# A change to a kernel

A Trainium2 kernel in raw Bass. Each change is traced through the code before it is run; then its result is given, and at the end why.

## The inputs

From the reference program:

~~~python
D_MODEL = 1024
BATCH = 1
SEQ = 512
DEPTH = 2
CHUNK = 64
Q_BLOCK = 128
EPS = 1e-6
ROPE_THETA = 10000.0
CONV_DIM = D_MODEL
CONV_W = 3
SSD_HEADS = 16
SSD_HEAD_DIM = 64
SSD_DIM = SSD_HEADS * SSD_HEAD_DIM
SSD_GROUPS = 2
SSD_STATE = 64
SSD_CONV_W = 4
SSD_CONV_DIM = SSD_DIM + 2 * SSD_GROUPS * SSD_STATE
IN_EVEN = 3 * CONV_DIM + SSD_DIM + SSD_CONV_DIM + SSD_HEADS
MIX_EVEN = CONV_DIM + SSD_DIM
DIFF_HEADS = 8
DIFF_HEAD_DIM = 64
D_FF = 2816
N_EXPERTS = 8
TOP_K = 2
MOE_BLOCK = 128
N_EVEN = (DEPTH + 1) // 2
N_ODD = DEPTH // 2
kernel_name = "hybrid_conv_ssd_diffattn_moe_trunk"
~~~

The reference program's inputs, by name, type and shape:

~~~text
x: float32 [1, 512, 1024]
even_norm_mix: float32 [1, 1024]
even_w_in: float32 [1, 1024, 5392]
even_conv_w: float32 [1, 3, 1024]
ssd_conv_w: float32 [1, 4, 1280]
ssd_conv_b: float32 [1, 1280]
ssd_dt_bias: float32 [1, 16]
ssd_a_log: float32 [1, 16]
ssd_d: float32 [1, 16]
ssd_norm_g: float32 [1, 1024]
even_w_out: float32 [1, 2048, 1024]
even_norm_ffn: float32 [1, 1024]
ffn_w_gate: float32 [1, 1024, 2816]
ffn_w_up: float32 [1, 1024, 2816]
ffn_w_down: float32 [1, 2816, 1024]
odd_norm_mix: float32 [1, 1024]
attn_w_qkv: float32 [1, 1024, 3072]
attn_q_norm: float32 [1, 64]
attn_k_norm: float32 [1, 64]
attn_lambda_q1: float32 [1, 64]
attn_lambda_k1: float32 [1, 64]
attn_lambda_q2: float32 [1, 64]
attn_lambda_k2: float32 [1, 64]
attn_sub_norm: float32 [1, 128]
attn_w_o: float32 [1, 1024, 1024]
odd_norm_ffn: float32 [1, 1024]
moe_w_router: float32 [1, 1024, 8]
moe_w_gate: float32 [1, 8, 1024, 2816]
moe_w_up: float32 [1, 8, 1024, 2816]
moe_w_down: float32 [1, 8, 2816, 1024]
~~~

## The kernel

This version passes the check below. Parts that the changes do not touch are left out, as marked.

~~~python
import math
import numpy as np
import concourse.bass as bass
from concourse import mybir
F32 = mybir.dt.float32
F32R = mybir.dt.float32r
I32 = mybir.dt.int32
U32 = mybir.dt.uint32
ALU = mybir.AluOpType
ACT = mybir.ActivationFunctionType
AX = mybir.AxisListType
P = 128
D = 1024
SEQ = 512
NT = SEQ // P
KD = D // P
EPS = 1e-6
SSD_HEADS, SSD_HD, SSD_N = 16, 64, 64
GROUP_HEADS = SSD_HEADS // 2
XBC_TILES = (D + 4 * SSD_N) // P
COL_CG, COL_HV, COL_Z, COL_XBC = D, 2 * D, 3 * D, 4 * D
COL_END = 4 * D + XBC_TILES * P + SSD_HEADS
HEADS, HD = 16, 64
# ... lines 24 to 30 stand in the diff
HALF_UNITS = (HALF_FT + 1) // 2
E = 8
CAP = 160
FREE = 132
SMALL = 3
WIDE = E - SMALL
WIDTHS = (CAP,) + (FREE,) * (WIDE - 1) + (P,) * SMALL
EXTRA = 7
MAXPASS = E + EXTRA
ROUNDS = FT // 2
WSLOTS = 4
S_CHUNKS = 6
S_RAW = 6
# ... lines 44 to 49 left out
AHEAD = 3
# ... lines 51 to 58 left out
U_QKV = U_FF + 2 * FF_HALF
U_WO = U_QKV + 24
N_UNITS = U_WO + 8
# ... lines 62 to 67 left out
def build_trunk(nc, t, y_dram, h_slots):
    base = (nc.sbuf_base + 63) // 64 * 64
    top = nc.sbuf_usable_end
    def place(name, shape, dtype, offset):
        n = int(np.prod(shape[1:])) * 4
        assert base + offset + n <= top, (name, base + offset + n - top)
        return nc.alloc_sbuf_tensor_at(name, shape, dtype, offset=base + offset), offset + n
    x_sb, o = place("x_sb", [P, NT, D], F32, 0)
    act_a_hi, o = place("act_a_hi", [P, KD, SEQ], F32R, o)
    act_a_lo, o_b = place("act_a_lo", [P, KD, SEQ], F32R, o)
    act_b_hi, o = place("act_b_hi", [P, KD, SEQ], F32R, o_b)
    act_b_lo, o = place("act_b_lo", [P, KD, SEQ], F32R, o)
# ... lines 80 to 83 left out
    htmp, o = place("htmp", [P, D], F32, o)
    ident, o = place("ident", [P, P], F32, o)
# ... lines 86 to 90 left out
    stat, o = place("stat", [P, 64], F32, o)
    scratch = o
    xbcT, o = place("xbcT", [P, XBC_TILES, SEQ], F32, scratch)
# ... lines 94 to 106 left out
    conv_acc, cg_sb = htmp[:, 0:SEQ], htmp[:, SEQ:2 * SEQ]
    o_xs = scratch + XBC_TILES * SEQ * 4 + NT * D * 4
    xbc_in, o2 = place("xbc_in", [P, 2, 516], F32, o_xs)
    xbc_acc, o2 = place("xbc_acc", [P, 2, SEQ], F32, o2)
    dt_rows, o2 = place("dt_rows", [P, SEQ], F32, o2)
    rows_sb, o2 = place("rows_sb", [P, P], F32, o2)
    htmp2, o2 = place("htmp2", [P, D], F32, scratch + XBC_TILES * SEQ * 4)
    htmp3, o2 = place("htmp3", [P, D], F32, scratch + 65536 - D * 4)
    normed = {0: (htmp, htmp2), 2: (htmp, htmp3), 3: (htmp, htmp3)}
    ff_hi, o = place("ff_hi", [P, HALF_FT, SEQ], F32R, scratch)
    ff_lo, o = place("ff_lo", [P, HALF_FT, SEQ], F32R, o)
    ff_gate, o = place("ff_gate", [P, 2, SEQ], F32, o)
    ff_val, o = place("ff_val", [P, 2, SEQ], F32, o)
    q_tok, o = place("q_tok", [P, NT, D], F32, scratch)
    k_tok, o = place("k_tok", [P, NT, D], F32, o)
    v_tok, o = place("v_tok", [P, NT, D], F32, o)
    trig, o = place("trig", [P, NT, 2, 32], F32, o)
    rot_c, o = place("rot_c", [P, 2, NT, HD], F32, o)
    rot_s, o = place("rot_s", [P, 2, NT, HD], F32, o)
    att_small, o = place("att_small", [P, 8 * HD], F32, o)
    head_ss, o = place("head_ss", [P, 64], F32, o)
    rot_tmp, o = place("rot_tmp", [P, SEQ], F32, o_b)
    rot_sum, o = place("rot_sum", [P, SEQ], F32, o)
# ... lines 130 to 139 stand in the diff
    sq_dump, _ = place("sq_dump", [P, D], F32, scratch)
    ps = nc.alloc_psum_tensor("ps", [P, 8, 512], F32)
    def tile_of(n, j):
        return NT - 1 - j if n == 4 else j
    def flat(ap):
        return ap.bitcast(F32)
    sems = {}
    def sem(name):
        sems[name] = nc.alloc_semaphore(name)
        return sems[name]
    unit_in = [sem(f"unit_in{i}") for i in range(RAW_SLOTS)]
    hi_done, lo_done, unit_used = sem("hi_done"), sem("lo_done"), sem("unit_used")
# ... lines 152 to 162 left out
    z_evac = sem("z_evac")
    cg_evac, cghv_ready, bg_used, ya_hi, ya_lo = (sem("cg_evac"), sem("cghv_ready"), sem("bg_used"),
                                                  sem("ya_hi"), sem("ya_lo"))
    xs_turned, ssd_small, seg_done = sem("xs_turned"), sem("ssd_small"), sem("seg_done")
    xs_evac, es_ready, seg_exp = sem("xs_evac"), sem("es_ready"), sem("seg_exp")
    dtri_ready, xdt_ready, xw_ready = sem("dtri_ready"), sem("xdt_ready"), sem("xw_ready")
    mix_ready, ssd_out, state_ready = sem("mix_ready"), sem("ssd_out"), sem("state_ready")
    dx_ready, y_evac, y_sq, y_rms = sem("dx_ready"), sem("y_evac"), sem("y_sq"), sem("y_rms")
    acc_evac, v_evac, v_rest = sem("acc_evac"), sem("v_evac"), sem("v_rest")
    ff_silu, ff_mul, ff_hi_done, ff_lo_done = sem("ff_silu"), sem("ff_mul"), sem("ff_hi_done"), sem("ff_lo_done")
    lam_exp, qk_sq, qk_rms, qk_ready = sem("lam_exp"), sem("qk_sq"), sem("qk_rms"), sem("qk_ready")
    qk_root = sem("qk_root")
# ... lines 175 to 182 stand in the diff
    def feature_unit(w, c):
        return w[:, c:c + P].rearrange("(k p) n -> p k n", p=P), (KD, P)
    def token_unit(w, k0, c, n=2):
        return w[k0 * P:(k0 + n) * P, c:c + 512].rearrange("(k p) n -> p k n", p=P), (n, 512)
    w_in, w_out = t["even_w_in"][0], t["even_w_out"][0]
    w_gate, w_up, w_down = t["ffn_w_gate"][0], t["ffn_w_up"][0], t["ffn_w_down"][0]
    w_qkv, w_o = t["attn_w_qkv"][0], t["attn_w_o"][0]
    units = [feature_unit(w_in, COL_XBC + P * f) for f in range(XBC_TILES)]
    units += [feature_unit(w_in, COL_END - P)]
    units += [token_unit(w_in, 2 * k, COL_Z + 512 * g) for g in range(2) for k in range(4)]
    units += [feature_unit(w_in, c + P * a) for a in range(KD) for c in (COL_CG, COL_HV, 0)]
    units += [token_unit(w_out, 2 * k, 512 * g) for g in range(2) for k in range(8)]
# ... lines 195 to 206 left out
    for s, at in enumerate((scratch, scratch + 24576, NT * D * 4 + 24576, NT * D * 4)):
        wg, o = place(f"w_gate{s}", [P, KD, 2 * P], F32, at)
# ... lines 209 to 214 left out
    w_router, o = place("w_router", [P, KD, E], F32, scratch + 57344)
# ... lines 216 to 219 left out
    assert o <= scratch + 65536
    moe_ss = rt[:, 0:16]
    iota_e, iota_w = rt[:, 272:280], rt[:, 280:296]
    def load_expert_round(sp, e, r, s):
        wg, wu, wd = w_slots[s]
        c = slice(2 * P * r, 2 * P * (r + 1))
# ... lines 226 to 228 left out
    def turn_h(pe, tt):
        pe.wait_ge(h_made, tt + 1)
        for half in range(2):
# ... lines 232 to 234 left out
            for j in range(4):
                c = (4 * half + j) * P
                mm = pe.transpose(ps[:, 4 + i % 4, j * P:(j + 1) * P], h_tok[:, tt, c:c + P], ident[:])
# ... lines 238 to 241 left out
    def _(sp):
# ... lines 243 to 264 left out
        for u in range(N_UNITS):
# ... lines 266 to 281 left out
            if u == U_FF + 2 * FF_HALF - 6:
                sp.wait_ge(ff_lo_done, FT)
                sp.dma_start(trig[:], t["rope"].rearrange("(t p) a c -> p t a c", p=P)).then_inc(att_in, 16)
                for i, name in enumerate(("attn_q_norm", "attn_k_norm", "attn_lambda_q1", "attn_lambda_k1",
                                          "attn_lambda_q2", "attn_lambda_k2")):
                    sp.dma_start(att_small[:, HD * i:HD * i + HD],
# ... lines 288 to 292 left out
    def _(pe):
# ... lines 294 to 351 left out
        def turn(n, tt, source):
            pe.wait_ge(h_ready, NT * n + tt + 1)
            for half in range(2):
# ... lines 355 to 358 left out
                for j in range(4):
                    c = (4 * half + j) * P
                    mm = pe.transpose(ps[:, bank, j * P:(j + 1) * P], source(tile_of(n, tt))[:, c:c + P], ident[:])
# ... lines 362 to 366 left out
        def first_features(n, u0, bank_free=None):
            for half in range(2):
                turned_parts(n, 2 * half + 1)
                cut = slice(256 * half, 256 * half + 256)
# ... lines 371 to 438 left out
        pe.transpose(ps[:, 0, 0:N_ROWS], rows_sb[0:N_ROWS, :], ident[0:N_ROWS, 0:N_ROWS]).then_inc(rows_turned, 1)
# ... lines 440 to 447 left out
        for tt in range(NT):
            mm = pe.transpose(ps[:, 5, tt * P:(tt + 1) * P], dt_rows[:, tt * P:(tt + 1) * P], ident[:])
# ... lines 450 to 454 left out
        def ssd_first(c):
            ts = slice(c * P, (c + 1) * P)
# ... lines 457 to 463 left out
            for f in range(KD):
                pe.transpose(ps[:, 4 + f // 4, (f % 4) * P:(f % 4 + 1) * P], xbcT[:, f, ts], ident[:])
            pe.transpose(ps[:, 3, 0:P], xbcT[:, KD, ts], ident[:]).then_inc(xs_turned, 1)
# ... lines 467 to 470 left out
            for g in range(2):
                r = slice(64 * g, 64 * g + 64)
# ... lines 473 to 484 left out
        def ssd_second(c):
            ts = slice(c * P, (c + 1) * P)
# ... lines 487 to 494 left out
            if c >= 1:
                for g in range(2):
                    r = slice(64 * g, 64 * g + 64)
                    mm = pe.matmul(ps[:, 6 + g, :], xbcT[r, KD + 1, ts], state[r, :], start=True, stop=True)
            if c < NT - 1:
                pe.wait_ge(es_ready, c + 1)
                for g in range(2):
                    r = slice(64 * g, 64 * g + 64)
# ... lines 503 to 566 left out
        for i, source in enumerate((q_tok, k_tok)):
            for pair in range(PAIRS):
                n = 8 * i + pair
                if n >= 4:
                    pe.wait_ge(qk_evac[n % 2], n // 2 - 1)
                for tt in range(NT):
                    mm = pe.transpose(ps[:, n % 4, tt * P:(tt + 1) * P],
                                      source[:, tt, pair * P:(pair + 1) * P], ident[:])
                mm.then_inc(qk_turned, 1)
        pe.wait_ge(qk_evac[0], 8)
        pe.wait_ge(qk_evac[1], 8)
        pe.wait_ge(v_evac, 6)
        pe.wait_ge(v_rest, 2)
        def heads_tile(tt):
# ... lines 581 to 592 stand in the diff
                    pe.matmul(ps[:, b, 0:w], qT[r, pair, i * P:(i + 1) * P], kT[r, pair, 0:w],
                              start=True, stop=False, skip_group_check=True)
# ... lines 595 to 616 stand in the diff
        pe.wait_ge(heads_evac, N)
        def turn_h_two():
            pe.wait_ge(acc_evac, 44)
            turn_h(pe, 0)
            turn_h(pe, 1)
        token_out_last(G_WO + 1, U_WO + 4, KD, of(act_b_hi, act_b_lo), turn_h_two)
    @block.scalar
    def _(act):
        made = [0]
        def high_parts(upto):
            while made[0] <= min(upto, N_UNITS - 1):
                u = made[0]
                act.wait_ge(unit_in[u % RAW_SLOTS], 16 * (u // RAW_SLOTS + 1))
                if u >= HL_SLOTS:
                    act.wait_ge(unit_used, u - HL_SLOTS + 1)
                act.activation(w_hi[:, u % HL_SLOTS, 0:size(u)], raw[:, u % RAW_SLOTS, 0:size(u)],
                               ACT.Copy).then_inc(hi_done, 1)
                made[0] += 1
        def after(u):
            high_parts(u + AHEAD)
            act.wait_ge(unit_used, u + 1)
        def root_mean_square(k, tt, dump):
            act.drain()
            act.activation(dump, x_sb[:, tt, :], ACT.Square, accum_out=stat[:, 8 * k + tt:8 * k + tt + 1])
            act.drain()
            act.activation(stat[:, 8 * k + 4 + tt:8 * k + 5 + tt], stat[:, 8 * k + tt:8 * k + tt + 1], ACT.Sqrt,
                           scale=1.0 / D, bias=stat[:, 60:61]).then_inc(rms_done, 1)
        def turned_high(n, hi, u0, scale=1.0, last_two=None):
            for tt in range(NT):
                if n == 0:
                    high_parts(tt)
                elif tt == 1:
                    high_parts(u0 + AHEAD)
                if last_two and tt == 2:
                    last_two()
                for half in range(2):
                    i = 8 * n + 2 * tt + half
                    act.wait_ge(turned, i + 1)
                    act.activation(hi[:, 4 * half:4 * half + 4, tile_of(n, tt) * P:(tile_of(n, tt) + 1) * P],
                                   ps[:, TURN_BANK[n] + (2 * tt + half) % 4, :].rearrange("p (a b) -> p a b", a=4),
                                   ACT.Copy, scale=scale).then_inc(hi_ev, 1)
        def load_root_table():
            act.activation(stat[:, 62:63], stat[:, 60:61], ACT.Sqrt)
# ... lines 660 to 666 left out
        def norm_by_tile(k, n, u0, tile_ready):
# ... lines 668 to 670 left out
            def high(tt):
                for half in range(2):
                    i = 8 * n + 2 * tt + half
                    act.wait_ge(turned, i + 1)
                    act.activation(act_a_hi[:, 4 * half:4 * half + 4, tt * P:(tt + 1) * P],
                                   ps[:, TURN_BANK[n] + i % 4, :].rearrange("p (a b) -> p a b", a=4),
                                   ACT.Copy).then_inc(hi_ev, 1)
# ... lines 678 to 690 left out
        for f in range(XBC_TILES + 1):
            if f < XBC_TILES:
# ... lines 693 to 695 left out
                act.activation(xbc_in[:, f % 2, 3:515], ps[:, f % 4, :], ACT.Copy).then_inc(xbc_evac, 1)
# ... lines 697 to 700 left out
        act.activation(dt_rows[:], ps[:, 4, :], ACT.Copy).then_inc(dt_evac, 1)
        for g in range(2):
            high_parts(U_Z + 4 * g + AHEAD)
# ... lines 704 to 709 left out
        act.activation(dts[:, 3, :], dts[:, 2, :], ACT.Exp, scale=-1.0)
        act.activation(small[:, 48:64], small[:, 16:32], ACT.Exp).then_inc(dt_exp, 1)
        def ssd_first(c):
# ... lines 713 to 716 left out
            act.activation(xs[:, 0:512], ps[:, 4, :], ACT.Copy)
            act.activation(xs[:, 512:1024], ps[:, 5, :], ACT.Copy)
            act.wait_ge(ssd_small, c + 1)
            act.activation(b_tok[:], ps[:, 3, 0:P], ACT.Copy).then_inc(xs_evac, 1)
# ... lines 721 to 723 left out
            act.activation(es[:], ps[:, 3, 128:176], ACT.Exp).then_inc(es_ready, 1)
# ... lines 725 to 728 left out
        def decays(c, h):
            act.wait_ge(seg_done, 4 * c + h + 1)
            act.activation(mix[:, 4 * h:4 * h + 4, :], ps[:, 6 + h % 2, :].rearrange("p (a b) -> p a b", a=4),
                           ACT.Exp).then_inc(seg_exp, 1)
        def ssd_second(c):
            act.wait_ge(y_evac, c + 1)
            for g in range(2):
                act.activation(xw[:, 512 * g:512 * g + 512], zs[:, c, 512 * g:512 * g + 512], ACT.Square,
                               accum_out=stat[:, 40 + 2 * c + g:41 + 2 * c + g])
            act.drain().then_inc(y_sq, 1)
        for a in range(KD):
# ... lines 740 to 742 left out
            act.activation(cg_sb, ps[:, 0, :], ACT.Copy).then_inc(cg_evac, 1)
            if a % 2:
                decays(a // 2, 2)
            high_parts(U_A + 3 * a + 2 + AHEAD)
# ... lines 747 to 750 left out
            act.activation(act_b_hi[:, a, :], conv_acc, ACT.Copy).then_inc(ya_hi, 1)
            if a == KD - 1:
                high_parts(U_OUT + 1 + AHEAD)
            (ssd_second if a % 2 else ssd_first)(a // 2)
        act.drain()
        act.activation(stat[:, 48:56], stat[:, 40:48], ACT.Sqrt, scale=2.0 / D,
                       bias=stat[:, 60:61]).then_inc(y_rms, 1)
# ... lines 758 to 761 left out
        for half in range(2):
            u0 = U_FF + half * FF_HALF
            for f in range(HALF_FT):
# ... lines 765 to 769 left out
                high_parts(u0 + 2 * f + 1 + AHEAD)
# ... lines 771 to 773 left out
                act.activation(ff_hi[:, f, :], ff_val[:, n % 2, :], ACT.Copy).then_inc(ff_hi_done, 1)
            high_parts(min(u0 + FF_HALF - 1 + AHEAD, U_QKV - 1))
# ... lines 776 to 778 left out
        act.activation(head_ss[:, 34:36], head_ss[:, 32:34], ACT.Exp).then_inc(lam_exp, 1)
        for g in range(6):
            for i in range(4):
                high_parts(U_QKV + 4 * g + i + AHEAD)
            act.wait_ge(unit_used, U_QKV + 4 * g + 4)
            if g < 4:
                for tt in range(NT):
# ... lines 786 to 790 left out
                    act.activation(head_ss[:, 8:16], head_ss[:, 0:8], ACT.Sqrt, scale=1.0 / HD,
                                   bias=stat[:, 60:61]).then_inc(qk_root, 1)
                    if tt in (1, 2):
                        high_parts(U_QKV + 4 * (g + 1) + AHEAD + tt - 1)
            else:
                for tt in range(NT if g == 4 else 2):
                    act.activation(v_tok[:, tt, 512 * (g - 4):512 * (g - 4) + 512], ps[:, 4 * (g % 2) + tt, :],
                                   ACT.Copy).then_inc(v_evac, 1)
            if g == 3:
                act.activation(stat[:, 62:63], stat[:, 60:61], ACT.Exp)
        for n in range(0, 16, 2):
            act.wait_ge(qk_turned, n + 1)
# ... lines 803 to 833 stand in the diff
        act.activation(head_ss[:, 32:40], head_ss[:, 0:8], ACT.Sqrt, scale=1.0 / P,
                       bias=stat[:, 60:61]).then_inc(o_rms, 1)
        turned_high(4, act_b_hi, U_WO, small[:, 63:64])
        high_parts(N_UNITS - 1)
        def moe_roots(tt):
            act.wait_ge(acc_evac, 45 + tt)
            act.drain()
            act.activation(sq_dump[:], x_sb[:, tt, :], ACT.Square, accum_out=moe_ss[:, tt:tt + 1])
            act.drain()
            act.activation(moe_ss[:, 4 + tt:5 + tt], moe_ss[:, tt:tt + 1], ACT.Sqrt, scale=1.0 / D,
                           bias=stat[:, 60:61]).then_inc(moe_rms, 1)
        def keep_hT(tt):
            for half in range(2):
                i = 2 * tt + half
                act.wait_ge(h_turned, i + 1)
                act.activation(hT[:, 4 * half:4 * half + 4, tt * P:(tt + 1) * P],
                               ps[:, 4 + i % 4, :].rearrange("p (a b) -> p a b", a=4), ACT.Copy).then_inc(hT_made, 1)
# ... lines 851 to 859 left out
    def _(pool):
        made = [0]
        def low_parts(upto):
            while made[0] <= min(upto, N_UNITS - 1):
                u = made[0]
                pool.wait_ge(hi_done, u + 1)
                pool.tensor_tensor(w_lo[:, u % HL_SLOTS, 0:size(u)], raw[:, u % RAW_SLOTS, 0:size(u)],
                                   flat(w_hi[:, u % HL_SLOTS, 0:size(u)]), ALU.subtract).then_inc(lo_done, 1)
                made[0] += 1
        pool.memset(ones[:], 1.0)
        pool.memset(ident[:], 0.0)
        pool.drain()
        pool.affine_select(ident[:], ident[:], [[-1, P]], ALU.not_equal, 1.0, base=0, channel_multiplier=1)
# ... lines 873 to 877 left out
        low_parts(U_A + AHEAD - 1)
# ... lines 879 to 908 left out
        for a in range(KD):
# ... lines 910 to 912 left out
            low_parts(U_A + 3 * a + 2 + AHEAD)
            pool.wait_ge(ya_hi, a + 1)
            pool.tensor_tensor(act_b_lo[:, a, :], conv_acc, flat(act_b_hi[:, a, :]),
                               ALU.subtract).then_inc(ya_lo, 1)
            (ssd_second if a % 2 else ssd_first)(a // 2)
        pool.iota(iota_e, [[1, 8]], base=0, channel_multiplier=0, allow_small_or_imprecise_dtypes=True)
        pool.iota(iota_w, [[1, 16]], base=0, channel_multiplier=0, allow_small_or_imprecise_dtypes=True)
        low_parts(U_FF + AHEAD - 1)
        for half in range(2):
            u0 = U_FF + half * FF_HALF
            for f in range(HALF_FT):
                n = half * HALF_FT + f
                low_parts(u0 + 2 * f + 1 + AHEAD)
                pool.wait_ge(ff_hi_done, n + 1)
# ... lines 927 to 932 stand in the diff
        def norm(k):
            n = (0, 2, 3)[k]
            dve.wait_ge(gain_in, 16 * (n + 1))
            for tt in range(NT):
                dve.wait_ge(rms_done, 4 * k + tt + 1)
                r = stat[:, 8 * k + 4 + tt:8 * k + 5 + tt]
                dve.reciprocal(r, r)
                dve.drain()
                if tt >= 2:
                    dve.wait_ge(turned, 8 * n + 2 * tt - 2)
                dve.scalar_tensor_tensor(normed[n][tt % 2][:], x_sb[:, tt, :], r, gain[:], ALU.mult,
                                         ALU.mult).then_inc(h_ready, 1)
# ... lines 945 to 950 left out
        def turned_low(n, tt, hi, lo, scale=1.0):
            cut = slice(tile_of(n, tt) * P, (tile_of(n, tt) + 1) * P)
            for half in range(2):
                dve.wait_ge(hi_ev, 8 * n + 2 * tt + half + 1)
                dve.scalar_tensor_tensor(lo[:, 4 * half:4 * half + 4, cut],
                                         ps[:, TURN_BANK[n] + (2 * tt + half) % 4, :].rearrange(
                                             "p (a b) -> p a b", a=4), scale, flat(hi[:, 4 * half:4 * half + 4, cut]),
                                         ALU.mult, ALU.subtract).then_inc(lo_ev, 1)
        def add_tile(g, tt, c0):
            xx = x_sb[:, tt, c0:c0 + 512]
            dve.tensor_tensor(xx, ps[:, 4 * (g % 2) + tt, :], xx, ALU.add).then_inc(acc_evac, 1)
        def norm_tile(k, n, tt):
            dve.wait_ge(rms_done, 4 * k + tt + 1)
            r = stat[:, 8 * k + 4 + tt:8 * k + 5 + tt]
# ... lines 965 to 990 left out
        def add_to_x(g, last_unit, c0):
            dve.wait_ge(unit_used, last_unit + 1)
            for tt in range(NT):
                xx = x_sb[:, tt, c0:c0 + 512]
                dve.tensor_tensor(xx, ps[:, 4 * (g % 2) + tt, :], xx, ALU.add).then_inc(acc_evac, 1)
        dve.memset(stat[:, 60:61], EPS)
# ... lines 997 to 1000 left out
        for f in range(XBC_TILES):
# ... lines 1002 to 1006 left out
            dve.tensor_scalar(acc, src[:, 0:512], w[0], col(R_SBIAS + f), ALU.mult, ALU.add)
            for j in range(1, 4):
                dve.drain()
                ins = dve.scalar_tensor_tensor(acc, src[:, j:j + 512], w[j], acc, ALU.mult, ALU.add)
# ... lines 1011 to 1014 left out
        dve.tensor_tensor(v3, ps[:, 5, :].rearrange("p (t c) -> p t c", t=NT)[:, :, P - 16:P],
                          small[:, 0:16].unsqueeze(1).to_broadcast([P, NT, 16]), ALU.add)
# ... lines 1017 to 1021 left out
        dve.tensor_scalar(r, u, 2.0, None, ALU.add)
# ... lines 1023 to 1030 left out
        for m in (15, 13, 11, 9, 7, 5, 3):
            dve.drain()
            dve.scalar_tensor_tensor(s, s, 1.0 / m, q, ALU.add, ALU.mult)
        dve.drain()
        dve.scalar_tensor_tensor(s, s, 1.0, r, ALU.add, ALU.mult)
# ... lines 1036 to 1038 left out
        dve.scalar_tensor_tensor(dts[:, 0, :], dts[:, 0, :], 0.0, s, ALU.max, ALU.add)
# ... lines 1040 to 1055 left out
        def ssd_second(c):
# ... lines 1057 to 1060 left out
            every = slice(0, P)
# ... lines 1062 to 1066 left out
            if c < NT - 1:
                if c == 0:
                    dve.tensor_copy(state[:], ps[:, 3, :]).then_inc(state_ready, 1)
                else:
                    for g in range(2):
                        r = slice(64 * g, 64 * g + 64)
                        dve.tensor_tensor(grouped(state[r, :]), grouped(state[r, :]), spread(r, 32 + 8 * g), ALU.mult)
                    dve.drain()
                    dve.tensor_tensor(state[:], ps[:, 3, :], state[:], ALU.add).then_inc(state_ready, 1)
            dve.wait_ge(dx_ready, c + 1)
            for g in range(2):
                dve.tensor_tensor(xw[:, 512 * g:512 * g + 512], ps[:, 4 + g, :], xw[:, 512 * g:512 * g + 512], ALU.add)
            dve.drain()
            if c >= 1:
                dve.tensor_tensor(xw[:], xw[:], xdt[:], ALU.add)
                dve.drain()
            dve.tensor_tensor(zs[:, c, :], zs[:, c, :], xw[:], ALU.mult).then_inc(y_evac, 1)
        for a in range(KD):
# ... lines 1085 to 1094 left out
            for j in (1, 2):
                dve.drain()
                dve.scalar_tensor_tensor(conv_acc, conv_in[:, j:j + 512], w[j], conv_acc, ALU.mult, ALU.add)
# ... lines 1098 to 1105 left out
        dve.reciprocal(stat[:, 48:56], stat[:, 48:56])
        dve.drain()
        for c in range(NT):
            for g in range(2):
                z = zs[:, c, 512 * g:512 * g + 512]
                ins = dve.scalar_tensor_tensor(z, z, stat[:, 48 + 2 * c + g:49 + 2 * c + g],
# ... lines 1112 to 1117 left out
        add_and_norm(1, G_OUT + 1, U_OUT + 15)
        for half in range(2):
            u0 = U_FF + half * FF_HALF
            for f in range(HALF_FT):
                n = half * HALF_FT + f
                dve.wait_ge(unit_used, u0 + 2 * f + 2)
                dve.wait_ge(ff_silu, n + 1)
                if n >= 2:
                    dve.wait_ge(ff_lo_done, n - 1)
                dve.tensor_tensor(ff_val[:, n % 2, :], ps[:, HID_BANK[half] + 2 * (n % 2) + 1, :], ff_gate[:, n % 2, :],
                                  ALU.mult).then_inc(ff_mul, 1)
            add_to_x(G_DOWN[half], u0 + 2 * HALF_FT + HALF_UNITS - 1, 0)
            if half == 0:
# ... lines 1131 to 1136 stand in the diff
            cos, sin = trig[:, :, 0, :], trig[:, :, 1, :]
            dve.tensor_tensor(rot_c[:, i, :, 0:32], cos, b1, ALU.mult)
            dve.tensor_tensor(rot_c[:, i, :, 32:64], cos, b2, ALU.mult)
            dve.scalar_tensor_tensor(rot_s[:, i, :, 0:32], sin, -1.0, b2, ALU.mult, ALU.mult)
            dve.tensor_tensor(rot_s[:, i, :, 32:64], sin, b1, ALU.mult)
        for m in range(2):
            a1, a2 = (att_small[:, HD * (2 + 2 * m + j):HD * (3 + 2 * m + j)] for j in (0, 1))
            dve.tensor_tensor(a1, a1, a2, ALU.mult)
            dve.drain()
            dve.reduce_sum(head_ss[:, 32 + m:33 + m], a1, AX.X)
        dve.drain().then_inc(lam_exp, 1)
        dve.wait_ge(lam_exp, 2)
        dve.tensor_tensor(head_ss[:, 36:37], head_ss[:, 35:36], head_ss[:, 34:35], ALU.subtract)
        dve.drain()
        dve.tensor_scalar(stat[:, 61:62], head_ss[:, 36:37], -LAMBDA_INIT, None, ALU.add)
# ... lines 1152 to 1158 stand in the diff
            for tt in range(NT):
                n = 4 * g + tt
                bank = ps[:, 4 * (g % 2) + tt, :].rearrange("p (h d) -> p h d", h=8)
                c3 = rot_c[:, i, tt, :].unsqueeze(1).to_broadcast([P, 8, HD])
                s3 = rot_s[:, i, tt, :]
                tmp, tot = (b[:].rearrange("p (h d) -> p h d", h=8) for b in (rot_tmp, rot_sum))
                dve.wait_ge(qk_sq, n + 1)
                dve.reduce_sum(head_ss[:, 0:8], sq_tmp[:].rearrange("p (h d) -> p h d", h=8),
                               AX.X).then_inc(qk_rms, 1)
                dve.tensor_tensor(tot, bank, c3, ALU.mult)
                dve.tensor_tensor(tmp[:, :, 0:32], bank[:, :, 32:64],
                                  s3[:, 0:32].unsqueeze(1).to_broadcast([P, 8, 32]), ALU.mult)
# ... lines 1171 to 1173 left out
                dve.tensor_tensor(tot, tot, tmp, ALU.add)
                dve.wait_ge(qk_root, n + 1)
                dve.reciprocal(head_ss[:, 16:24], head_ss[:, 8:16])
                dve.drain()
                dve.tensor_tensor(dst[:, tt, 512 * (g % 2):512 * (g % 2) + 512].rearrange("p (h d) -> p h d", h=8),
                                  tot, head_ss[:, 16:24].unsqueeze(2).to_broadcast([P, 8, HD]),
                                  ALU.mult).then_inc(qk_ready, 1)
                dve.drain()
        items = [(pair, i) for i in reversed(range(NT)) for pair in range(PAIRS)]
        N = len(items)
        dve.wait_ge(unit_used, U_QKV + 24)
        for tt in (2, 3):
            dve.tensor_copy(v_tok[:, tt, 512:1024], ps[:, 4 + tt, :]).then_inc(v_rest, 1)
        for n in range(1, 16, 2):
            dve.wait_ge(qk_turned, n + 1)
            dve.tensor_copy((qT, kT)[n // 8][:, n % 8, :], ps[:, n % 4, :]).then_inc(qk_evac[1], 1)
        dve.tensor_scalar(small[:, 63:64], small[:, 63:64], 1.0 - LAMBDA_INIT, None, ALU.mult)
        def heads_norm(j):
            tt = NT - 1 - j
            if j in (0, NT - 1):
                dve.wait_ge(o_rms, 1 + (j > 0))
                c = slice(40, 64) if j == 0 else slice(32, 40)
                dve.reciprocal(head_ss[:, c], head_ss[:, c])
                dve.drain()
            v = o_tok[:, tt, :].rearrange("p (h d) -> p h d", h=8)
            dve.tensor_tensor(v, v, head_ss[:, 32 + 8 * tt:40 + 8 * tt].unsqueeze(2).to_broadcast([P, 8, P]),
# ... lines 1200 to 1237 stand in the diff
        add_to_x(G_WO, U_WO + 3, 0)
        def moe_norm(tt):
            dve.wait_ge(moe_rms, tt + 1)
            r = moe_ss[:, 4 + tt:5 + tt]
            dve.reciprocal(r, r)
            dve.drain()
            dve.scalar_tensor_tensor(h_tok[:, tt, :], x_sb[:, tt, :], r, gain[:], ALU.mult,
                                     ALU.mult).then_inc(h_made, 1)
        dve.wait_ge(gain_in, 80)
        for tt in (0, 1):
            dve.wait_ge(tile_sum, 7 + tt)
            add_tile(G_WO + 1, tt, 512)
# ... lines 1250 to 1257 left out
    return dict(block=block, turn_h=turn_h, h_tok=h_tok, hT=hT, hT_made=hT_made, acc_evac=acc_evac, scratch=scratch, x_sb=x_sb, sem=sem, place=place, ps=ps, gain=gain, gain_in=gain_in, ident=ident, ones=ones,
                t_incl=t_incl, stat=stat, w_slots=w_slots, gate_in=gate_in, up_in=up_in, down_in=down_in, moe_in=moe_in, w_router=w_router,
                rt=rt, idx=idx, top_i=top_i, pass_t=pass_t, load_expert_round=load_expert_round,
                t_moe=(t["moe_w_gate"][0], t["moe_w_up"][0], t["moe_w_down"][0]))
def build_experts(nc, out, y_dram, h_slots, x_sb, sem, place, ps, gain, gain_in, ident, ones, t_incl, stat,
                  w_slots, gate_in, up_in, down_in, moe_in, w_router, rt, idx, top_i, pass_t, load_expert_round,
                  block, turn_h, h_tok, hT, hT_made, acc_evac, scratch, t_moe):
# ... lines 1265 to 1270 left out
    place_no, o3 = place("place_no", [P, CAP], F32, scratch + 49152)
    pick, _ = place("pick", [P, NT, CAP], F32, o3)
# ... lines 1273 to 1279 left out
    y_higher, _ = place("y_higher", [P, NT, D], F32, NT * D * 4)
    w_home = (scratch, scratch + 24576, NT * D * 4 + 24576, NT * D * 4)
# ... lines 1282 to 1293 left out
    s_x0_lo, _ = place("s_x0_lo", [P, KD, P], F32R, o_s)
# ... lines 1295 to 1349 left out
    def _(sp):
# ... lines 1351 to 1364 left out
        def load_small(t):
# ... lines 1366 to 1376 left out
            for r in range(S_CHUNKS):
                c = slice(512 * r, min(512 * r + 512, FT * P))
# ... lines 1379 to 1429 left out
        for tt in range(NT):
# ... lines 1431 to 1434 left out
    def _(pe):
        def keep_clock(n, bank):
            for _ in range(n):
                pe.matmul(ps[:, bank, :], ident[:], x_sb[:, 0, 0:512], start=True, stop=True)
# ... lines 1439 to 1470 left out
        def turn_x_main():
            for k in range(KD):
                mm = pe.transpose(ps[:, 6 + k // 4, (k % 4) * P:(k % 4 + 1) * P], x_rows[:, k * P:(k + 1) * P],
                                  ident[:])
            mm.then_inc(x_turned, 1)
        def turn_x_rest(bank=6):
            for k in range(KD):
                mm = pe.transpose(ps[:, bank, k * CAP2:(k + 1) * CAP2], x_rows2[0:CAP2, k * P:(k + 1) * P],
                                  ident[0:CAP2, 0:CAP2])
            mm.then_inc(x_turned, 1)
        def turn_y(lo, n, bank=6):
            for k in range(KD):
                mm = pe.transpose(ps[0:n, bank + k // 4, (k % 4) * P:(k % 4 + 1) * P], yT[:, k, lo:lo + n], ident[:])
# ... lines 1484 to 1536 left out
        def small_pass(t):
# ... lines 1538 to 1543 left out
            def hidden_cols(u0, r, bank, then=None):
                n = 512 if r < S_CHUNKS - 1 else 256
                per = 1024 // n
                for i in range(chunk_units(r)):
                    wait_low(pe, u0 + i)
                    for j in range(per):
                        k = per * i + j
                        mm = products(ps[:, bank, 0:n], xh[:, k, :], xl[:, k, :], u0 + i, slice(n * j, n * j + n),
# ... lines 1552 to 1555 left out
            def turn_hidden(r):
# ... lines 1557 to 1564 left out
                for b in range(chunk_units(r)):
                    mm = pe.transpose(ps[:, 6 + r % 2, b * P:(b + 1) * P], s_hid[:, r % 2, b * P:(b + 1) * P], ident[:])
                mm.then_inc(s_hid_turned, 1)
            def down_rows(r, then=None):
# ... lines 1569 to 1571 left out
                for i in range(chunk_units(r)):
                    wait_low(pe, u0 + i)
                    c = slice(i * P, (i + 1) * P)
                    for h in range(2):
                        mm = products(ps[:, h, :], s_hid_hi[:, r % 2, c], s_hid_lo[:, r % 2, c], u0 + i,
                                      slice(512 * h, 512 * h + 512), r == 0 and i == 0, 4 * r + i == FT - 1)
# ... lines 1578 to 1642 left out
    def _(act):
        act.wait_ge(gate_diff, 1)
        act.activation(gdiff[:, 4:8], gdiff[:, 0:4], ACT.Exp).then_inc(gate_exp, 1)
        act.activation(table_spare, gdiff[:, 0:4], ACT.Silu)
        for b in range(2):
            act.wait_ge(picked, b + 1)
            act.activation(xT[:, 3 * b:3 * b + 3, :], ps[:, b, 0:3 * CAP].rearrange("p (a b) -> p a b", a=3),
                           ACT.Copy).then_inc(xT_started, 1)
        def gate_act(f, bank):
            act.activation(silu_g[:, f % 2, :], ps[:, bank, 0:CAP], ACT.Silu).then_inc(silu_done, 1)
        def copy_y(dst, rows, bank=6):
            for h in range(2):
                ins = act.activation(dst[0:rows, 512 * h:512 * h + 512], ps[0:rows, bank + h, :], ACT.Copy)
            ins.then_inc(y_copied, 1)
        def small_x_high(t):
            act.wait_ge(x_turned, 2 * WIDE + t + 1)
            for h in range(2):
                act.activation(s_x_hi[t % 2][:, 4 * h:4 * h + 4, :], ps[:, 6 + h, :].rearrange("p (a b) -> p a b", a=4),
                               ACT.Copy).then_inc(s_x_high, 1)
        made = [0]
        def high_parts(upto):
            while made[0] <= min(upto, SMALL * S_UNITS - 1):
# ... lines 1665 to 1671 left out
                act.activation(s_hi[u % S_HL][:], s_raw[q % S_RAW][:, u % 2, :], ACT.Copy).then_inc(s_high, 1)
                made[0] += 1
        def small_pass(t):
            def hidden_high(r):
# ... lines 1676 to 1678 left out
                act.activation(s_hid_hi[:, r % 2, 0:n], ps[:, 6 + r % 2, 0:n], ACT.Copy).then_inc(s_hid_high, 1)
# ... lines 1680 to 1704 left out
        def small_y_copy(t, h):
# ... lines 1706 to 1709 left out
            act.activation(y_rows[:, 512 * h:512 * h + 512], ps[:, h, :], ACT.Copy).then_inc(s_y_copied, 1)
# ... lines 1711 to 1745 left out
    def _(pool):
# ... lines 1747 to 1769 left out
    def _(dve):
        dve.memset(ones8, 1.0)
        dve.tensor_scalar(back_no, iota_e, -1.0, float(E - 1), ALU.mult, ALU.add)
# ... lines 1773 to 1775 left out
        for tt in range(NT):
# ... lines 1777 to 1779 left out
        for tt in range(NT):
# ... lines 1781 to 1791 left out
        dve.tensor_tensor(sel, onehot[:, 0:32], onehot[:, 32:64], ALU.add).then_inc(sel_made, 1)
        dve.wait_ge(ranked, 1)
        dve.reduce_sum(cnt, ps[:, 7, 64:96].rearrange("p (t e) -> p e t", t=NT), AX.X)
        dve.tensor_copy(rank, ps[:, 7, 0:32])
        dve.drain()
        dve.scalar_tensor_tensor(key, cnt, float(E), back_no, ALU.mult, ALU.add)
# ... lines 1798 to 1811 left out
        dve.reduce_sum(mine, w3, AX.X)
        dve.wait_ge(places_ready, 1)
        dve.drain()
        for tt in range(NT):
# ... lines 1816 to 1820 left out
        dve.reduce_sum(pos, work.rearrange("p (e j) -> p e j", e=8), AX.X)
        dve.drain()
        dve.memset(width_e, float(WIDTHS[-1]))
        for p in range(E - 1):
            if WIDTHS[p] > WIDTHS[p + 1]:
                dve.tensor_scalar(more, pos, p + 0.5, float(WIDTHS[p] - WIDTHS[p + 1]), ALU.is_lt, ALU.mult)
                dve.drain()
                dve.tensor_tensor(width_e, width_e, more, ALU.add)
# ... lines 1829 to 1832 left out
        for k in range(1, (SEQ - WIDTHS[-1] + CAP - 1) // CAP):
            dve.drain()
            dve.scalar_tensor_tensor(more, first_more, float(CAP * k), more, ALU.is_gt, ALU.add)
        dve.drain()
        dve.tensor_tensor_scan(end, ones8, more, 0.0, ALU.mult, ALU.add)
# ... lines 1838 to 1842 left out
        dve.tensor_scalar(delta_e, first_more, float(CAP), float(E * CAP), ALU.mult, ALU.add)
# ... lines 1844 to 1857 left out
        dve.tensor_tensor(r3, r3, base_e.unsqueeze(1).to_broadcast([P, NT, E]), ALU.add)
        dve.drain()
        dve.tensor_tensor(rank, rank, over, ALU.add)
# ... lines 1861 to 1864 left out
        dve.reduce_sum(slot_f, work.rearrange("p (j e) -> p j e", j=8), AX.X)
# ... lines 1866 to 1871 left out
        dve.tensor_scalar(slot_i, chosen, -1.0, None, ALU.add)
# ... lines 1873 to 1877 left out
        dve.reduce_sum(pass_e, s3[:, :, 0:E].rearrange("p e w -> p w e"), AX.X)
# ... lines 1879 to 1882 left out
        dve.tensor_scalar(gdiff[:, 8:12], gdiff[:, 4:8], 1.0, None, ALU.add)
# ... lines 1884 to 1893 left out
        for k in range(2):
            dve.tensor_tensor(gate[:, 4 * k:4 * k + 4], work[:, 8 * k:8 * k + 4], work[:, 8 * k + 4:8 * k + 8], ALU.add)
# ... lines 1896 to 1916 left out
        def low_parts(upto):
            while made[0] <= min(upto, SMALL * S_UNITS - 1):
                u = made[0]
                low_part(dve, u).then_inc(s_low, 1)
                made[0] += 1
        def small_pass(t):
# ... lines 1923 to 1928 left out
            for r in range(S_CHUNKS):
                g = t * S_CHUNKS + r
                n = 512 if r < S_CHUNKS - 1 else 256
                if t == 0 and r == 0:
                    low_parts(2)
                    dve.wait_ge(down_done, WIDE * ROUNDS)
                    copy_acc()
                low_parts(up_unit(t, r) - 1 + S_AHEAD)
# ... lines 1937 to 1940 left out
                low_parts(up_unit(t, r) + chunk_units(r) - 1 + S_AHEAD)
# ... lines 1942 to 1949 left out
                if r >= 1:
                    low_parts(down_unit(t, r - 1) + chunk_units(r - 1) - 1 + S_AHEAD)
# ... lines 1952 to 1992 left out
        for k, got in enumerate((y_lower, y_higher)):
            for tt in range(NT):
# ... lines 1995 to 1998 left out
                ins = dve.scalar_tensor_tensor(x_sb[:, tt, :], got[:, tt, :], gate[:, j:j + 1], x_sb[:, tt, :],
                                               ALU.mult, ALU.add)
# ... lines 2001 to 2012 left out
def rope_table():
    inv = (1.0 / (10000.0 ** (np.arange(0, HD, 2, dtype=np.float32) / HD))).astype(np.float32)
    ang = np.arange(SEQ, dtype=np.float32)[:, None] * inv[None, :]
    return np.stack([np.cos(ang), np.sin(ang)], axis=1).astype(np.float32)
def kernel(**inputs):
# ... lines 2018 to 2026 left out
    t["rope"] = nc.dram_tensor("in_rope", (SEQ, 2, HD // 2), F32, kind="ExternalInput").ap()
    out = nc.dram_tensor("out_x", (1, SEQ, D), F32, kind="ExternalOutput").ap()
    build(nc, t, out)
    return run_bass_kernel_spmd(nc, [arrays], core_ids=[0]).results[0]["out_x"]
~~~

## The check

Each version is built for the chip and then run in the instruction-level simulator with its race detector on. The run must end, and the outputs must be finite and agree with the reference within bounds. A version can fail by a data race, a semaphore race, a deadlock, NaN or inf, wrong values, a read of memory that it has not written, or a refusal by the build. The simulator fills memory that was never written with NaN and refuses most reads of bytes that still belong to an earlier tile.

## Change 1, to the kernel above

~~~diff
--- before.py
+++ after.py
@@ -24,7 +24,7 @@
 PAIRS = HEADS // 2
 SCALE = 1.0 / math.sqrt(HD)
 LAMBDA_INIT = 0.8 - 0.6 * math.exp(-0.3)
-NEG = -1e30
+MASKED = 1e30
 FF = 2816
 FT = FF // P
 HALF_FT = FT // 2
@@ -130,10 +130,10 @@
     sq_tmp, o = place("sq_tmp", [P, SEQ], F32, o)
     qT, o = place("qT", [P, KD, SEQ], F32, SEQ * NT * 4 * 2)
     kT, o = place("kT", [P, KD, SEQ], F32, o)
-    probs, o = place("probs", [P, 2, 2, SEQ], F32, scratch)
+    probs, o = place("probs", [P, 3, 2, SEQ], F32, scratch)
     diff, o = place("diff", [P, 2, SEQ], F32, o)
-    diffT, o = place("diffT", [P, 2, SEQ], F32, o)
-    soft, _ = place("soft", [P, 4, 8], F32, scratch + 65536)
+    diffT, o = place("diffT", [P, 2, SEQ], F32, scratch + 3 * NT * D * 4)
+    soft, _ = place("soft", [P, 8, 8], F32, scratch + 65536)
     o_tok, o = place("o_tok", [P, NT, D], F32, scratch + NT * D * 4)
     h_tok, _ = place("h_tok", [P, NT, D], F32, NT * D * 4)
     hT, _ = place("hT", [P, KD, SEQ], F32, 2 * NT * D * 4)
@@ -175,8 +175,9 @@
     qk_turned, qk_evac = sem("qk_turned"), (sem("q_evac_even"), sem("q_evac_odd"))
     scores_done, bias_ready, exp_done, diff_ready = (sem("scores_done"), sem("bias_ready"),
                                                      sem("exp_done"), sem("diff_ready"))
-    diff_turned, diffT_ready, heads_out, heads_evac = (sem("diff_turned"), sem("diffT_ready"),
-                                                       sem("heads_out"), sem("heads_evac"))
+    diff_turned, heads_out, heads_evac = sem("diff_turned"), sem("heads_out"), sem("heads_evac")
+    diffT_ready = (sem("diffT_even"), sem("diffT_odd"))
+    share_ready, o_sq, o_sum = sem("share_ready"), sem("o_sq"), sem("o_sum")
     o_rms = sem("o_rms")
     tile_sum = sem("tile_sum")
     moe_rms, h_made, h_turned, hT_made = sem("moe_rms"), sem("h_made"), sem("h_turned"), sem("hT_made")
@@ -581,12 +582,12 @@
             return o_tok[:, tt, :]
         items = [(pair, i) for i in reversed(range(NT)) for pair in range(PAIRS)]
         N = len(items)
-        for n in range(N + 3):
+        for n in range(N + 4):
             if n < N:
                 pair, i = items[n]
                 w = P * (i + 1)
                 if n >= 2:
-                    pe.wait_ge(exp_done, 2 * (n - 1))
+                    pe.wait_ge(exp_done, n - 1)
                 for m in range(2):
                     r = slice(64 * m, 64 * m + 64)
                     b = 2 * (n % 2) + m
@@ -595,22 +596,22 @@
                     mm = pe.matmul(ps[:, b, w - 64:w], att_small[r, 0:P], att_small[r, P:P + 64],
                                    start=False, stop=True, skip_group_check=True)
                 mm.then_inc(scores_done, 1)
-            if 2 <= n < N + 2:
-                pair, i = items[n - 2]
-                pe.wait_ge(diff_ready, n - 1)
-                if n >= 4:
-                    pe.wait_ge(diffT_ready, n - 3)
+            if 3 <= n < N + 3:
+                pair, i = items[n - 3]
+                pe.wait_ge(diff_ready, n - 2)
+                if n >= 5:
+                    pe.wait_ge(diffT_ready[(n - 5) % 2], (n - 5) // 2 + 1)
                 for b in range(i + 1):
-                    mm = pe.transpose(ps[:, 4 + n % 2, b * P:(b + 1) * P],
-                                      diff[:, n % 2, b * P:(b + 1) * P], ident[:])
+                    mm = pe.transpose(ps[:, 4 + (n - 3) % 2, b * P:(b + 1) * P],
+                                      diff[:, (n - 3) % 2, b * P:(b + 1) * P], ident[:])
                 mm.then_inc(diff_turned, 1)
-            if n >= 3:
-                pair, i = items[n - 3]
-                pe.wait_ge(diffT_ready, n - 2)
-                if n >= 5:
-                    pe.wait_ge(heads_evac, n - 4)
+            if n >= 4:
+                pair, i = items[n - 4]
+                pe.wait_ge(diffT_ready[(n - 4) % 2], (n - 4) // 2 + 1)
+                if n >= 6:
+                    pe.wait_ge(heads_evac, n - 5)
                 for b in range(i + 1):
-                    mm = pe.matmul(ps[:, 6 + (n - 3) % 2, 0:P], diffT[:, (n - 3) % 2, b * P:(b + 1) * P],
+                    mm = pe.matmul(ps[:, 6 + (n - 4) % 2, 0:P], diffT[:, (n - 4) % 2, b * P:(b + 1) * P],
                                    v_tok[:, b, pair * P:(pair + 1) * P], start=(b == 0), stop=(b == i))
                 mm.then_inc(heads_out, 1)
         first_tokens(4, U_WO, heads_tile, act_b_hi, act_b_lo)
@@ -803,31 +804,32 @@
             act.activation((qT, kT)[n // 8][:, n % 8, :], ps[:, n % 4, :], ACT.Copy).then_inc(qk_evac[0], 1)
         items = [(pair, i) for i in reversed(range(NT)) for pair in range(PAIRS)]
         N = len(items)
-        for n in range(N + 3):
+        for n in range(N + 5):
             if n < N:
                 pair, i = items[n]
                 w = P * (i + 1)
                 act.wait_ge(bias_ready, n + 1)
-                if n >= 2:
-                    act.wait_ge(diff_ready, n - 1)
+                if n >= 3:
+                    act.wait_ge(diff_ready, n - 2)
                 for m in range(2):
-                    act.activation(probs[:, n % 2, m, 0:w], ps[:, 2 * (n % 2) + m, 0:w], ACT.Exp, scale=SCALE,
-                                   bias=soft[:, n % 4, m:m + 1], accum_out=soft[:, n % 4, 2 + m:3 + m])
-                    act.drain().then_inc(exp_done, 1)
-            if 2 <= n < N + 2:
-                pair, i = items[n - 2]
+                    act.activation(probs[:, n % 3, m, 0:w], ps[:, 2 * (n % 2) + m, 0:w], ACT.Exp, scale=-1.0,
+                                   bias=soft[:, n % 8, m:m + 1], accum_out=soft[:, n % 8, 2 + m:3 + m])
+                act.drain().then_inc(exp_done, 1)
+            if 3 <= n < N + 3 and n % 2:
+                pair, i = items[n - 3]
                 w = P * (i + 1)
-                act.wait_ge(diff_turned, n - 1)
-                if n >= 4:
-                    act.wait_ge(heads_out, n - 3)
-                act.activation(diffT[:, n % 2, 0:w], ps[:, 4 + n % 2, 0:w], ACT.Copy).then_inc(diffT_ready, 1)
-            if n >= 3:
-                pair, i = items[n - 3]
-                act.wait_ge(heads_evac, n - 2)
+                act.wait_ge(diff_turned, n - 2)
+                if n >= 5:
+                    act.wait_ge(heads_out, n - 4)
+                act.activation(diffT[:, 0, 0:w], ps[:, 4, 0:w], ACT.Copy).then_inc(diffT_ready[0], 1)
+            if n >= N - PAIRS + 5:
+                pair, i = items[n - 5]
+                act.wait_ge(heads_evac, n - 4)
                 act.drain()
                 act.activation(sq_tmp[:, 0:P], o_tok[:, i, pair * P:(pair + 1) * P], ACT.Square,
                                accum_out=head_ss[:, 8 * i + pair:8 * i + pair + 1])
             if n == N - 1:
+                act.wait_ge(o_sum, NT - 1)
                 act.activation(head_ss[:, 40:64], head_ss[:, 8:32], ACT.Sqrt, scale=1.0 / P,
                                bias=stat[:, 60:61]).then_inc(o_rms, 1)
         act.drain()
@@ -927,6 +929,29 @@
                 pool.tensor_tensor(ff_lo[:, f, :], ff_val[:, n % 2, :], flat(ff_hi[:, f, :]),
                                    ALU.subtract).then_inc(ff_lo_done, 1)
             low_parts(u0 + FF_HALF - 1 + AHEAD)
+        low_parts(U_WO + AHEAD - 1)
+        items = [(pair, i) for i in reversed(range(NT)) for pair in range(PAIRS)]
+        N = len(items)
+        def square_half(k, h):
+            tt, c = NT - 1 - k, slice(512 * h, 512 * h + 512)
+            pool.wait_ge(heads_evac, PAIRS * (k + 1))
+            pool.tensor_tensor(htmp[:, c], o_tok[:, tt, c], o_tok[:, tt, c], ALU.mult).then_inc(o_sq, 1)
+        for n in range(N):
+            pair, i = items[n]
+            w = P * (i + 1)
+            b = n % 2
+            pool.wait_ge(share_ready, n + 1)
+            if n >= 2:
+                pool.wait_ge(diff_turned, n - 1)
+            pool.tensor_scalar(diff[:, b, 0:w], probs[:, n % 3, 1, 0:w], soft[:, n % 8, 6:7], None, ALU.mult)
+            pool.drain()
+            pool.tensor_tensor(diff[:, b, 0:w], diff[:, b, 0:w], probs[:, n % 3, 0, 0:w], ALU.add
+                               ).then_inc(diff_ready, 1)
+            k, at = (n - 12) // PAIRS, (n - 12) % PAIRS
+            if 0 <= k < NT - 1 and at < 2:
+                if at == 0 and k:
+                    pool.wait_ge(o_sum, k)
+                square_half(k, at)
         low_parts(N_UNITS - 1)
     @block.vector
     def _(dve):
@@ -1131,6 +1156,8 @@
                 add_to_x(G_DOWN[0] + 1, u0 + FF_HALF - 1, 512)
         add_and_norm(2, G_DOWN[1] + 1, U_QKV - 1)
         dve.wait_ge(att_in, 128)
+        dve.tensor_scalar(att_small[:, 0:HD], att_small[:, 0:HD], -SCALE, None, ALU.mult)
+        dve.drain()
         for i in range(2):
             g1, g2 = att_small[:, HD * i:HD * i + 32], att_small[:, HD * i + 32:HD * i + 64]
             b1, b2 = (g.unsqueeze(1).to_broadcast([P, NT, 32]) for g in (g1, g2))
@@ -1152,7 +1179,7 @@
         dve.memset(att_small[:, 0:192], 0.0)
         dve.drain()
         for r in (0, 64):
-            dve.memset(att_small[r:r + 1, 0:64], NEG)
+            dve.memset(att_small[r:r + 1, 0:64], MASKED)
             dve.memset(att_small[r:r + 1, 128:192], 1.0)
         for g in range(4):
             dst, i = (q_tok, k_tok)[g // 2], g // 2
@@ -1200,38 +1227,40 @@
                               ALU.mult).then_inc(h_ready, 1)
             if j >= 2:
                 turned_low(4, j - 2, act_b_hi, act_b_lo, small[:, 63:64])
-        for n in range(N + 3):
+        for n in range(N + 4):
             if n < N:
                 pair, i = items[n]
                 w = P * (i + 1)
-                s2 = soft[:, n % 4, :]
                 dve.wait_ge(scores_done, n + 1)
-                for m in range(2):
-                    dve.reduce_max(s2[:, 6 + m:7 + m], ps[:, 2 * (n % 2) + m, 0:w], AX.X)
-                dve.drain()
-                dve.tensor_scalar(s2[:, 0:2], s2[:, 6:8], -SCALE, None, ALU.mult).then_inc(bias_ready, 1)
+                dve.tensor_reduce(soft[:, n % 8, 0:2], ps[:, 2 * (n % 2):2 * (n % 2) + 2, 0:w], AX.X, ALU.min
+                                  ).then_inc(bias_ready, 1)
+            if 3 <= n < N + 3 and n % 2 == 0:
+                pair, i = items[n - 3]
+                w = P * (i + 1)
+                dve.wait_ge(diff_turned, n - 2)
+                if n >= 5:
+                    dve.wait_ge(heads_out, n - 4)
+                dve.tensor_copy(diffT[:, 1, 0:w], ps[:, 5, 0:w]).then_inc(diffT_ready[1], 1)
+            if n >= 4:
+                pair, i = items[n - 4]
+                dve.wait_ge(heads_out, n - 3)
+                dve.tensor_scalar(o_tok[:, i, pair * P:(pair + 1) * P], ps[:, 6 + (n - 4) % 2, 0:P],
+                                  soft[:, (n - 4) % 8, 4:5], None, ALU.mult).then_inc(heads_evac, 1)
             if 1 <= n <= N:
-                pair, i = items[n - 1]
-                w = P * (i + 1)
-                b = (n - 1) % 2
-                s2 = soft[:, (n - 1) % 4, :]
-                dve.wait_ge(exp_done, 2 * n)
+                s2 = soft[:, (n - 1) % 8, :]
+                dve.wait_ge(exp_done, n)
                 dve.reciprocal(s2[:, 4:6], s2[:, 2:4])
                 dve.drain()
-                dve.tensor_scalar(s2[:, 5:6], s2[:, 5:6], s2[:, 2:3], stat[:, 61:62], ALU.mult, ALU.mult)
-                if n >= 3:
-                    dve.wait_ge(diff_turned, n - 2)
-                dve.drain()
-                dve.scalar_tensor_tensor(diff[:, b, 0:w], probs[:, b, 1, 0:w], s2[:, 5:6], probs[:, b, 0, 0:w],
-                                         ALU.mult, ALU.add).then_inc(diff_ready, 1)
-            if n >= 3:
-                pair, i = items[n - 3]
-                dve.wait_ge(heads_out, n - 2)
-                dve.tensor_scalar(o_tok[:, i, pair * P:(pair + 1) * P], ps[:, 6 + (n - 3) % 2, 0:P],
-                                  soft[:, (n - 3) % 4, 4:5], None, ALU.mult).then_inc(heads_evac, 1)
+                dve.scalar_tensor_tensor(s2[:, 6:7], s2[:, 5:6], stat[:, 61:62], s2[:, 2:3], ALU.mult, ALU.mult
+                                         ).then_inc(share_ready, 1)
+            if n in (15, 23, 31):
+                k = n // PAIRS - 1
+                i = NT - 1 - k
+                dve.wait_ge(o_sq, 2 * (k + 1))
+                dve.reduce_sum(head_ss[:, 8 * i:8 * i + 8], htmp[:].rearrange("p (h d) -> p h d", h=8), AX.X
+                               ).then_inc(o_sum, 1)
             if n > N:
                 heads_norm(n - N - 1)
-        heads_norm(NT - 2)
         heads_norm(NT - 1)
         for j in (NT - 2, NT - 1):
             turned_low(4, j, act_b_hi, act_b_lo, small[:, 63:64])
~~~

### Trace

1. The hunks in order.
- `NEG = -1e30` becomes `MASKED = 1e30`.
- `probs` grows to 3 slots, `diffT` moves to `scratch + 3 * NT * D * 4`, and `soft` grows to 8 slots.
- New semaphores: `diffT_ready` as a pair, `share_ready`, `o_sq`, `o_sum`.
- PE loop: `N + 4` trips, transposes 3 behind, products 4 behind, `exp_done` counted once per item.
- ACT loop: `N + 5` trips, `scale=-1.0`, even `diffT` copies only, squares only for the last tile.
- Pool: forms `diff`, and squares three tiles into `htmp`.
- DVE: scales the q gain by `-SCALE` and writes `MASKED`.
- DVE loop: one min-reduce, odd `diffT` copies, evacuation, share, `o_sum`, with norms inside.

2. Layout, relative to `scratch`. `probs` takes 3·2·512·4 = 12288 bytes and `diff` 4096, ending at 16384, exactly where `o_tok` starts (to 32768). `v_tok` is 32768..49152. `diffT` is 49152..53248, over `trig` (1024), `rot_c` (2048) and the first half of `rot_s` (52224..54272). `att_small`, which the mask matmul reads, starts at 54272 and is clear. The rotation tables are last read by DVE before any scores, and the first `diffT` write follows `scores_done`. `soft` grows 128 bytes past `scratch + 65536`; the total cannot be formed from the printed lines.

3. Does the sign work out? `att_small[:, 0:HD]` is `attn_q_norm` (i = 0 in the DMA list). It is scaled by -SCALE, with a drain before the rotation reads. The RMS comes from the raw bank, so scores are s = -SCALE·q·k. The mask adds +1e30. The bias is min s, and Exp computes exp(-s + min s), at most 1, with masked terms 0. This equals the old softmax. The lambda vectors start at column 128 and are untouched.

4. Share: col 6 = (1/sum1)·`stat[:, 61:62]`·sum0. Pool forms p1·share + p0, and evacuation multiplies by col 4 = 1/sum0. Same algebra as before. The reciprocal is drained before its read. On Pool, `tensor_scalar` reads SBUF only, and `pool.drain()` precedes the in-place add.

5. The min-reduce reads `ps[:, 2b:2b+2, 0:w]` and writes two columns: one PSUM input, SBUF output, `bias_ready` attached. The positional order `AX.X, ALU.min` has no printed counterpart, and the Trainium skill does not say.

6. Score banks. PE item n waits `exp_done >= n - 1`, meaning item n-2 is done, the last user of banks 2(n%2) and +1. The increment is on a drain after both activations, so it covers the accumulators, and it follows `bias_ready`, hence the min read. `probs[n%3]`: ACT waits `diff_ready >= n - 2`, item n-3 consumed. Closed.

7. Transpose side. At n = 10 PE turns item 7 into bank 5, after `diff_ready >= 8` and `diffT_ready[1] >= 3`; item 5 is the third odd item, the bank's last user. DVE at n = 10 copies slot 1 after `diff_turned >= 8` and `heads_out >= 6` (item 5 consumed). ACT at n = 11 does the same for item 8, bank 4, slot 0. Products of item 6 at n = 10 wait `diffT_ready[0] >= 4` (items 0, 2, 4, 6) and `heads_evac >= 5` (item 4 freed bank 6). Pool overwrites `diff[n%2]` after `diff_turned >= n - 1`, item n-2. Each increment of a `diffT_ready` member comes from one engine.

8. `soft` reuse: item n's last reader is its evacuation at DVE trip n+4, and slot n%8 is rewritten at trip n+8. Pool's read of col 6 precedes `diff_ready`, hence `heads_out`, hence that evacuation.

9. Deadlock? At even DVE trip n the copy of item n-3 needs PE trip n, hence Pool item n-3, hence `share_ready` n-2 from DVE trip n-2. The evacuation needs item n-4 copied by ACT at trip n-1, whose `bias_ready` n came from DVE trip n-1. At odd n item n-4 was copied by DVE at n-1. DVE's share at trip n needs `exp_done` n from ACT trip n-1. Every edge points back.

10. Pool squares at n = 12, 13 (k = 0), 20, 21, 28, 29. At 12, `heads_evac >= 8` was reached at DVE trip 11. DVE trip 15 waits `o_sq >= 2`; Pool item 13 needs `share_ready` 14 (DVE trip 14) and `diff_turned` 12 (PE trip 14). Trip 31 waits 6, from Pool 29, needing share 30. `o_sum` 1 arrives at trip 15, before Pool's wait at 20. ACT at n = 31 waits `o_sum >= 3`; DVE trip 31 needs nothing later from ACT than `exp_done` 31 (item 30) and the copies up to item 27. Closed.

11. `htmp` was last read by PE turning norm 3, before any scores. `o_tok` is rewritten by `heads_norm` only after DVE has waited `o_sq`. `head_ss[:, 8:32]` is filled for i = 3, 2, 1; ACT fills 0:8 from items 24..31 at n = 29..36, with `heads_evac >= n - 4`.

12. The tail. The old DVE evacuated item 31 at n = 34 before `heads_norm(1)`; now item 31 goes at n = 35, after `heads_norm(1)`. Can PE turn tile j = 1 into bank 7 before that evacuation? Turns go to `TURN_BANK[4] + (2*tt + half) % 4`, whose value is left out. If the base is 4, nothing orders bank 7, since `pe.wait_ge(heads_evac, N)` comes after `first_tokens`.

13. What do the printed lines suggest about the base? `turn_h` writes banks 4..7 from a callback passed to `token_out_last(G_WO + 1, ...)`, after `acc_evac` 44, the count reached before tile 0 of `G_WO + 1`. This suits `G_WO + 1` in 0..3 and `G_WO` in 4..7. First products of `G_WO` accumulate in its banks while turns fill the other half, so the turn base would be 0. Banks 0..3 are then free: h_ready 17 follows DVE's `exp_done` 32 at trip 32. Accumulation into banks 4..7 needs low parts from `turned_low(4, 0)` in `heads_norm(2)` at n = 35, after item 31's evacuation. The inference closes the question but is not a printed constant.

14. End of loops: `heads_norm(2)` at n = 35 waits `hi_ev`, from ACT after n = 36, which needs only `heads_evac` 32, given earlier in the same DVE trip. `heads_norm(3)` waits `o_rms` 2, also after ACT's loop.

15. Pool runs `low_parts(U_WO + AHEAD - 1)` first; ACT has made high parts to U_QKV + 23 + 3 = U_WO + 2, the same unit. No starvation.

16. No certain fault appears. The riskiest new access is the late evacuation of bank 7, closed by step 13's reading of the bank halves; lesser risks are the 128 bytes of `soft` and the reduce arguments. A pass is forecast, with a data race as the main alternative.

Verdict before the run: it passes the check (chance of passing: 77 in 100).

### Result

The version passed the check. It also gave the right result on a Trainium2 chip.

## Why change 1 passed

A near version deadlocked:

~~~text
DeadlockException: Deadlock detected!
simulate(): machine quiescent with 50 timeline(s) still parked — deadlock:
  core 0 I-5010: parked on SemWait { wait: SyncWait { sync_type: semaphore, id: 173, ant_name: Some("diff_ready"), wait_mode: sem_ge_imm, wait_value: Some(1), wait_reg: None }, receive_overhead_ns: 29 }
  core 0 I-509: parked on SemWait { wait: SyncWait { sync_type: semaphore, id: 105, ant_name: Some("lo_done"), wait_mode: sem_ge_imm, wait_value: Some(155), wait_reg: None }, receive_overhead_ns: 0 }
  core 0 I-6699: parked on SemWait { wait: SyncWait { sync_type: semaphore, id: 173, ant_name: Some("diff_ready"), wait_mode: sem_ge_im
~~~

From that version to this one:

~~~diff
--- before.py
+++ after.py
@@ -930,5 +930,5 @@
                                    ALU.subtract).then_inc(ff_lo_done, 1)
             low_parts(u0 + FF_HALF - 1 + AHEAD)
-        low_parts(U_WO + 3)
+        low_parts(U_WO + AHEAD - 1)
         items = [(pair, i) for i in reversed(range(NT)) for pair in range(PAIRS)]
         N = len(items)
~~~

The decisive rule comes from the code: before its item loop Pool may only ask for low parts whose high parts ACT makes before its own item loop. ACT's last such call is `high_parts(U_QKV + 4 * g + i + AHEAD)` at g = 5, i = 3, giving `U_QKV` + 26, which is `U_WO` + 2 with `U_WO = U_QKV + 24`. Pool's `low_parts(U_WO + AHEAD - 1)` stops at that same unit, with `AHEAD = 3`.

The near version called `low_parts(U_WO + 3)`. For unit `U_WO` + 3 Pool waits `hi_done` at `U_WO` + 4, while ACT has given `U_WO` + 3. ACT makes the next part only after its item loop, and that loop stops at trip n = 3 on `act.wait_ge(diff_ready, n - 2)`, value 1. Pool, the only engine that raises `diff_ready`, has not reached its item loop. PE's trip 3 waits for the same value, so the two printed `diff_ready` waits are likely PE and ACT, though the message names no engine. The `lo_done` 155 waiter is likely the loader, held by the missing low part; its lines are left out.

In this version Pool enters its loop and `diff_ready` rises. The simulator passed it, and the chip run was right too.

The trace in hindsight. Step 15 decided it: it matched Pool's last unit with ACT's, `U_WO` + 2 on both sides, the exact line in which the near version differs. 

Steps 12 and 13 rested on the unprinted `TURN_BANK[4]`; the race detector's pass settles that no race was seen on bank 7 in the simulated schedule, without printing the constant. The pass also settles step 5's doubt about the argument order of `tensor_reduce` and step 2's doubt about 128 more bytes for `soft`.

To carry over. When work that releases other engines moves onto a queue that also prepares weight parts, compare the last part that queue requests beforehand with the last part its supplier makes before the supplier itself waits for the moved work; one unit more closes a cycle.
